# Two-layer transformer mixing gated delta rule, SSD, attention, and MLP

A Trainium2 kernel in Tile, and a series of changes to it. Each change is traced through the code, then its result is given.

Each of two layers projects 1280 tokens (256 context, 1024 latent) with weights split into high and low F32R parts. The projections go to DRAM records, which a gated delta-rule scan, a two-directional SSD and a windowed attention read; `ssd` and `att` store into blocks of `R["mix"]`, which an output projection and an MLP follow. `ssd` and `att` walk up to ten units of 128 tokens in two halves (`att` skips units 0 and 1 in the last layer), with `front(u + 1)` written before `back(u)`. The tensor engine multiplies and transposes through PSUM pools, of three slots each in `ssd` and `att`; the vector and scalar engines evacuate PSUM, and they and GPSIMD scale tiles in SBUF. Waits come from tile accesses, slots from per-tag counts, and `rank` sets the scheduling priority of each unit.

## The inputs

The reference program's inputs, by name, type and shape:

~~~text
x: float32 [1, 1024, 1024]
c: float32 [1, 1024]
ctx: float32 [1, 256, 1024]
c_ctx: float32 [1024]
w_ada: float32 [2, 1024, 6144]
b_ada: float32 [2, 6144]
norm_g: float32 [2, 4, 1024]
w_in: float32 [2, 1024, 3364]
w_out: float32 [2, 1024, 1024]
attn_sink: float32 [2, 4]
ssd_conv_w: float32 [2, 896, 5]
ssd_conv_b: float32 [2, 896]
ssd_A_log: float32 [2, 2, 6]
ssd_dt_bias: float32 [2, 2, 6]
ssd_D: float32 [2, 6]
ssd_norm_g: float32 [2, 384]
dn_conv_w: float32 [2, 1152, 5]
dn_A_log: float32 [2, 2, 6]
dn_dt_bias: float32 [2, 2, 6]
dn_norm_g: float32 [2, 64]
w_mlp1: float32 [2, 1024, 4096]
w_mlp2: float32 [2, 4096, 1024]
~~~

## The kernel

This version passes the check below. Parts that the changes do not touch are left out, as marked.

~~~python
from contextlib import ExitStack
import numpy as np
import concourse.bass as bass
import concourse.tile as tile
from concourse import mybir
from concourse._compat import with_exitstack
F32 = mybir.dt.float32
F32R = mybir.dt.float32r
BF16 = mybir.dt.bfloat16
AF = mybir.ActivationFunctionType
ALU = mybir.AluOpType
AX = mybir.AxisListType
MULT, ADD, SUB, MAX = ALU.mult, ALU.add, ALU.subtract, ALU.max
D = 1024
LT = 1024
LC = 256
T = LT + LC
KB = D // 128
DEPTH = 2
DFF = 4 * D
EPS = 1e-6
NU = T // 128
CHUNKS = ((0, 256), (256, 512), (768, 512))
REV = [1, 0] + list(range(9, 1, -1))
ORD = (list(range(NU)), REV)
NEG = -1.0e30
PRI = dict(z=(3000, 0), r=(0, 100), s=(0, 100), c=(-500, 20), a=(0, 100))
CN = ("ident", "ones", "uinc", "linc", "ustr", "lstr", "uinc64", "linc64", "perm", "tri", "ustr64", "lstr64", "pair", "neg", "amp", "amn")
NF = 10
MIX = [2, 3, 4, 5, 6, 7, 0, 1]
UB = ((0, 1, 2, 9, 3), (8, 4, 7, 5, 6))
UPOS = {u: (b, i) for b, us in enumerate(UB) for i, u in enumerate(us)}
def _consts():
    p = np.arange(128)[:, None]
    f = np.arange(128)[None, :]
    same = (p // 64) == (f // 64)
    c = {}
# ... lines 38 to 61 left out
def _rope():
# ... lines 63 to 73 left out
    return out
def _fm(w, cols):
    w = w[:, :, cols]
    n = w.shape[2] // 128
    return np.ascontiguousarray(w.reshape(DEPTH, KB, 128, n, 128).transpose(0, 3, 2, 1, 4))
def _rows(v):
    return np.broadcast_to(v.reshape(DEPTH, 1, -1), (DEPTH, 128, int(np.prod(v.shape[1:]))))
def _prep(i):
# ... lines 82 to 94 left out
    fm = np.concatenate([
# ... lines 96 to 98 left out
        a(2956, 3340), a(1408, 1792), a(384, 512)])
    o["winf"] = _fm(win, fm)
    g = win[:, :, np.concatenate([a(1792, 1804), a(3340, 3364)])]
    o["wing"] = g.reshape(DEPTH, KB, 128, 36).transpose(0, 2, 1, 3)
    o["wout"] = _fm(f["w_out"], a(D))[:, :, :, MIX]
    o["w1"] = _fm(f["w_mlp1"], a(DFF))
    o["w2"] = f["w_mlp2"].reshape(DEPTH, 8, 4, 128, KB, 128).transpose(0, 1, 4, 3, 2, 5)
    dcw = f["dn_conv_w"].reshape(DEPTH, 9, 128, 5)[:, [3, 4, 5, 0, 1, 2, 6, 7, 8]]
# ... lines 107 to 116 left out
def rfirst(c):
    return 3 - c if c < 4 else 23 - c
@with_exitstack
def kernel_body(ctx: ExitStack, tc: tile.TileContext, a: dict, out: bass.AP, dbg=None):
    nc = tc.nc
    V, S, G, P = nc.vector, nc.scalar, nc.gpsimd, nc.tensor
    PSUM = bass.MemoryType.PSUM
    dram = ctx.enter_context(tc.tile_pool(name="dram", bufs=1, space=bass.MemoryType.DRAM))
    cp = ctx.enter_context(tc.tile_pool(name="cp", bufs=1))
    mp = ctx.enter_context(tc.tile_pool(name="mp", bufs=1))
    cst = cp.tile([128, NF, 128], F32, name="cst")
    csrc = a["cst"].rearrange("p (n f) -> p n f", f=128)
    nc.sync.dma_start(out=cst, in_=csrc[:, :NF])
    C = {n: cst[:, i] for i, n in enumerate(CN[:NF])}
    identb = cp.tile([128, 128], BF16, name="identb")
    V.tensor_copy(out=identb, in_=C["ident"])
    CB, CR = {}, {}
    with tc.tile_pool(name="cs0", bufs=1) as c0:
        cs2 = c0.tile([128, len(CN) - NF, 128], F32, name="cs2")
        nc.sync.dma_start(out=cs2, in_=csrc[:, NF:])
        for i, n in enumerate(CN[NF:]):
            d_, dt_ = (CR, F32R) if i < 3 else (CB, BF16)
            d_[n] = cp.tile([128, 128], dt_, name="c" + n)
            V.tensor_copy(out=d_[n], in_=cs2[:, i])
    pair = CR["pair"].bitcast(F32)
    mhalf = cp.tile([128, 6], F32, name="mhalf")
    V.memset(mhalf, -0.5)
    epst = cp.tile([128, 1], F32, name="epst")
    V.memset(epst, EPS)
    sc = cp.tile([128, KB, 32], F32, name="sc")
    nc.sync.dma_start(out=sc, in_=a["cv"])
    S.activation(out=sc, in_=sc, func=AF.Silu)
    wp = ctx.enter_context(tc.tile_pool(name="wp", bufs=3))
    def split_w(src, eng, b=128):
        n = src.shape[1]
        raw = wp.tile([128, 512], F32, tag="raw", name="raw")
        nc.sync.dma_start(out=raw[:, :n], in_=src)
        wh = wp.tile([128, 512], F32R, tag="wh", name="wh", bufs=2)
        wl = wp.tile([128, 512], F32R, tag="wl", name="wl", bufs=2)
        S.copy(out=wh[:, :n], in_=raw[:, :n])
        eng.tensor_tensor(out=wl[:, :n], in0=raw[:, :n], in1=wh[:, :n].bitcast(F32), op=SUB)
        return [w[:, :n].rearrange("p (a b) -> p a b", b=b) for w in (wh, wl)]
# ... lines 159 to 168 left out
    def ada_init(l):
        mod = mp.tile([128, 48, 2], F32, tag=f"mod{l}", name=f"mod{l}")
        bt = mp.tile([128, 48], F32, tag=f"bada{l}", name=f"bada{l}")
        nc.sync.dma_start(out=bt, in_=a["bada"][l])
        ngt = mp.tile([128, 4, KB], F32, tag=f"ngt{l}", name=f"ngt{l}")
        nc.sync.dma_start(out=ngt, in_=a["ng"][l])
        V.tensor_scalar(out=ngt, in0=ngt, scalar1=-1.0, scalar2=None, op0=MULT)
        mods[l] = [mod, bt, ngt, {}, {}]
    def ada(l, g, ap_, pp, sbp=None):
        mod, bt, ngt, s1s, ggs = mods[l]
        ps = pp.tile([128, 512], F32, tag="aps", name="aps")
        for r in range(2):
            for k in range(KB):
                w = ap_.tile([128, 4, 256], F32, tag="aw", name="aw")
# ... lines 183 to 186 left out
        sb = sbp.tile([128, 512], F32, tag="t2", name="asb", bufs=4) if sbp else ap_.tile([128, 512], F32, tag="asb", name="asb", bufs=1)
        S.copy(out=sb, in_=ps)
        pt = pp.tile([128, 512], F32, tag="aps", name="apt")
# ... lines 190 to 197 left out
        if g in (0, 2):
            w_ = g // 2
            s1 = mp.tile([128, KB, 2], F32, tag=f"s1{w_}{l}", name=f"s1{w_}{l}")
# ... lines 201 to 204 left out
        if g in (1, 2):
            w_ = g - 1
            gg = mp.tile([128, KB, 2], F32, tag=f"gg{w_}{l}", name=f"gg{w_}{l}")
# ... lines 208 to 211 left out
    def nrsqrt(ps, n, scale, tile_):
        y = tile_("y")
        S.activation(out=y[:, :n], in_=ps[:, :n], func=AF.Abs_reciprocal_sqrt, scale=scale, bias=epst)
        h = tile_("h")
        S.activation(out=h[:, :n], in_=y[:, :n], func=AF.Square, scale=float(np.sqrt(0.5 * scale)))
        V.scalar_tensor_tensor(out=h[:, :n], in0=ps[:, :n], scalar=EPS / scale, in1=h[:, :n], op0=ADD, op1=MULT)
        V.scalar_tensor_tensor(out=y[:, :n], in0=h[:, :n], scalar=1.5, in1=y[:, :n], op0=SUB, op1=MULT)
        return y
    def rstd_of(src, n, tile_, pp):
# ... lines 221 to 230 left out
        ps = pp[0].tile([128, 512], F32, tag=pp[1], name="nps")
# ... lines 232 to 263 left out
    def mixer_params(l):
        t = mp.tile([128, 58], F32, tag="prm", name="prm")
        nc.sync.dma_start(out=t, in_=a["prm"][l])
        cw = mp.tile([128, 16, 5], F32, tag="cw", name="cw")
        nc.sync.dma_start(out=cw, in_=a["convw"][l])
        cb = mp.tile([128, 7], F32, tag="cb", name="cb")
        nc.sync.dma_start(out=cb, in_=a["convb"][l])
        sg = mp.tile([128, 3], F32, tag="sg", name="sg")
        nc.sync.dma_start(out=sg, in_=a["sng"][l])
        dg = mp.tile([128, 1], F32, tag="dg", name="dg")
        nc.sync.dma_start(out=dg, in_=a["dng"][l])
        ae = mp.tile([128, 24], F32, tag="ae", name="ae")
        S.activation(out=ae, in_=t[:, 24:48], func=AF.Exp)
        sk8 = mp.tile([128, 4], F32, tag="sk8", name="sk8")
        V.tensor_scalar(out=sk8, in0=t[:, 48:52], scalar1=8.0, scalar2=None, op0=MULT)
        return dict(dtb=t[:, 0:24], ae=ae, sink=t[:, 48:52], sk8=sk8, Dp=t[:, 52:58], cw=cw, cb=cb, sg=sg, dg=dg)
    def gates(l, ap_, pool, prm):
        raw = ap_
        x = pool.tile([128, NU, 24], F32, name="gx")
        V.tensor_tensor(out=x, in0=raw[:, :, 0:24], in1=prm["dtb"].unsqueeze(1).to_broadcast([128, NU, 24]), op=ADD)
        e = pool.tile([128, NU, 24], F32, name="ge")
        S.activation(out=e, in_=x, func=AF.Abs)
        S.activation(out=e, in_=e, func=AF.Exp, scale=-1.0)
        z = pool.tile([128, NU, 24], F32, name="gz")
# ... lines 288 to 290 left out
        w = pool.tile([128, NU, 24], F32, name="gw")
# ... lines 292 to 296 left out
        sp = mp.tile([128, NU, 24], F32, tag="sp", name="sp")
        V.scalar_tensor_tensor(out=sp, in0=x, scalar=0.0, in1=e, op0=MAX, op1=ADD)
        ag = mp.tile([128, NU, 24], F32, tag="ag", name="ag")
        V.scalar_tensor_tensor(out=ag, in0=sp, scalar=-1.0, in1=prm["ae"].unsqueeze(1).to_broadcast([128, NU, 24]), op0=MULT, op1=MULT)
        beta = mp.tile([128, NU, 12], F32, tag="beta", name="beta")
        S.activation(out=beta, in_=raw[:, :, 24:36], func=AF.Sigmoid)
        return sp, ag, beta
    def in_proj(l, hl, prm, R, es):
        last = l == DEPTH - 1
        ip = es.enter_context(tc.tile_pool(name=f"ip{l}", bufs=2))
        i1 = es.enter_context(tc.tile_pool(name=f"i1{l}", bufs=1))
        pp = es.enter_context(tc.tile_pool(name=f"ipp{l}", bufs=3, space=PSUM))
        Q = {}
        UB = [i1.tile([128, T + 6], F32, name=f"ub{j}") for j in range(2)]
# ... lines 311 to 314 left out
        def block(bi, ctxs=True):
            cis = [ci for ci in range(3) if ctxs or ci]
            pss = {ci: pp.tile([128, 512], F32, tag="ps", name="ps") for ci in cis}
            proj(a["winf"][l, bi], pss, hl, G)
            return [CHUNKS[ci] + (pss[ci],) for ci in cis]
        def pre_conv(bi, cis):
            pss = {ci: pp.tile([128, 512], F32, tag="ps", name="ps") for ci in cis}
            proj(a["winf"][l, bi], pss, hl, G)
            for ci in cis:
                t0, n = CHUNKS[ci]
                o = 2 + t0 + (2 if t0 >= LC else 0)
                S.copy(out=UB[bi % 2][:, o:o + n], in_=pss[ci][:, :n])
        def conv(bi, ctxs=True, skip=()):
            u = UB[bi % 2]
            pre_conv(bi, [ci for ci in range(3) if ci not in skip and (ctxs or ci)])
            s = ip.tile([128, T], F32, tag="sil", name="sil", bufs=2)
# ... lines 331 to 341 left out
        def to_tm(s, dst, more=None):
            for u0 in (0, 4, 8):
                n = min(4, NU - u0)
                ps = Q["p"].tile([128, 4, 128], F32, tag="pq", name="pq")
                for j in range(n):
                    P.transpose(out=ps[:, j], in_=s[:, (u0 + j) * 128:(u0 + j + 1) * 128], identity=C["ident"])
                st = ip.tile([128, 4, 128], F32, tag="st", name="st")
# ... lines 349 to 353 left out
        def l2n(s, scale, tp):
            for t0, n in CHUNKS:
                sq = tp.tile([128, 512], F32, tag="lsq", name="lsq", bufs=4)
                S.activation(out=sq[:, :n], in_=s[:, t0:t0 + n], func=AF.Square)
                ps = Q["p"].tile([128, 512], F32, tag="pq", name="pl")
                P.matmul(out=ps[:, :n], lhsT=pair, rhs=sq[:, :n], start=True, stop=True)
                r = nrsqrt(ps, n, 1.0, lambda nm: tp.tile([128, 512], F32, tag="lsq", name="l" + nm, bufs=4))
                V.scalar_tensor_tensor(out=s[:, t0:t0 + n], in0=s[:, t0:t0 + n], scalar=-scale, in1=r[:, :n], op0=MULT, op1=MULT)
        gr = R["gdn"]
        kqv = gr[:, :, 0:768].rearrange("u p (h k t) -> p h u k t", h=6, k=2)
        def put_kq(s, j, w):
            for hp in range(2):
                for cc in range(2):
                    nc.sync.dma_start(out=kqv[64 * cc:64 * cc + 64, 2 * j + hp, :, w],
                                      in_=s.rearrange("p (u c t) -> p u c t", c=2, t=64)[64 * hp:64 * hp + 64, :, cc])
        def gate_cols(gs, cis):
            pss = {ci: pp.tile([128, 512], F32, tag="ps", name="ps") for ci in cis}
# ... lines 371 to 378 left out
        def first(extra, setup):
            with ExitStack() as e1:
                tp = e1.enter_context(tc.tile_pool(name=f"tm{l}", bufs=1))
                Q["p"] = e1.enter_context(tc.tile_pool(name=f"ipa{l}", bufs=3, space=PSUM))
                raw = tp.tile([128, NU, 36], F32, name="rawg")
                gs = tp.tile([36, T], F32, name="gcol")
# ... lines 385 to 392 left out
                ps = Q["p"].tile([128, 512], F32, tag="pq", name="pst")
# ... lines 394 to 398 left out
                def put_kd(j, u0, n, st):
                    for d in range(2):
                        e = tp.tile([128, 4, 2, 64], F32, tag="kd", name="kd", bufs=2)
                        G.tensor_tensor(out=e[:, :n], in0=st[:, :n].rearrange("p u (h x) -> p u h x", h=2),
                                        in1=parts[2][:, d, u0:u0 + n, 2 * j:2 * j + 2].unsqueeze(3).to_broadcast([128, n, 2, 64]), op=MULT)
                        o = 768 + 768 * d + 128 * j
                        nc.sync.dma_start(out=gr[u0:u0 + n, :, o:o + 128].rearrange("u p f -> p u f"), in_=e[:, :n].rearrange("p u h x -> p u (h x)"))
# ... lines 406 to 419 left out
        def rest_v():
            for j in range(3):
                s = conv(6 + j)
                to_tm(s, lambda u0, n, j=j: gr[u0:u0 + n, :, 1152 + 128 * j:1280 + 128 * j].rearrange("u p f -> p u f"))
        def open_rest(es2):
            Q["p"] = es2.enter_context(tc.tile_pool(name=f"ipb{l}", bufs=1, space=PSUM))
        def rest():
# ... lines 427 to 440 left out
            for j in range(3):
                s = ip.tile([128, T], F32, tag="sil", name="zs", bufs=2)
# ... lines 443 to 447 left out
            s = ip.tile([128, T], F32, tag="sil", name="va", bufs=2)
# ... lines 449 to 451 left out
            for j in range(3):
                for t0, n, ps in block(16 + j, ctxs=j == 2 or not last):
                    if t0 < LC:
                        x = ps[:, :n]
                    else:
                        rope = ip.tile([128, 2, 512], F32, tag="sil", name="rope", bufs=2)
                        nc.sync.dma_start(out=rope, in_=a["rope"][:, :, t0 - LC:t0 - LC + n])
                        x = ip.tile([128, 512], F32, tag="st", name="rx")
                        S.copy(out=x, in_=ps)
                        rt = Q["p"].tile([128, 512], F32, tag="pq", name="rt")
                        P.matmul(out=rt, lhsT=C["perm"], rhs=x, start=True, stop=True)
                        y = ip.tile([128, 512], F32, tag="st", name="ry")
# ... lines 464 to 466 left out
                    t = ip.tile([128, 2, 512], F32R, tag="sil", name="athl", bufs=2)
# ... lines 468 to 481 left out
        def gate_z():
            for j in range(3):
                s = ip.tile([128, T], F32, tag="sil", name="zg", bufs=2)
                for t0, n, ps in block(19 + j, ctxs=not last):
                    S.activation(out=s[:, t0:t0 + n], in_=ps[:, :n], func=AF.Silu)
                t0 = LC if last else 0
                nc.sync.dma_start(out=R["zg"][j, :, t0:], in_=s[:, t0:])
        return first, open_rest, rest_v, rest, gate_z
    def gdn_setup(l, ag, beta, R, es, pp):
        gp1 = es.enter_context(tc.tile_pool(name=f"gp1{l}", bufs=1, side="right"))
        g = ag.rearrange("p u (w d h) -> p u w d h", w=2, d=2)[:, :, 1]
        bt = beta.rearrange("p u (d h) -> p u d h", d=2)
        gh = gp1.tile([128, NU, 2, 6], F32R, name="gh")
        V.tensor_copy(out=gh, in_=g)
        gl = gp1.tile([128, NU, 2, 6], F32, name="gl")
        V.tensor_tensor(out=gl, in0=g, in1=gh.bitcast(F32), op=SUB)
        def seg(lt, x):
            ps = pp.tile([128, 512], F32, tag="pq", name="seg")
            P.matmul(out=ps[:, :60], lhsT=lt, rhs=x, start=True, stop=True)
            return ps[:, :60].rearrange("p (u h) -> p u h", h=6)
        egt = gp1.tile([128, 6, 2, NU], F32, name="egt")
        edec = gp1.tile([128, 2, NU, 6], F32, name="edec")
        nbeta = gp1.tile([128, 2, 2, 32], F32, name="nbeta")
        egl = mp.tile([128, 2 * NU, 6], F32, tag="egl", name="egl")
        V.memset(nbeta, 0.0)
        for d in range(2):
# ... lines 508 to 512 left out
            for hf in range(2):
# ... lines 514 to 516 left out
                else:
                    et = gp1.tile([128, NU, 6], F32, tag="et", name="et")
# ... lines 519 to 524 left out
        ps = pp.tile([128, 512], F32, tag="pq", name="egT")
        P.transpose(out=ps[:120, :128], in_=egt.rearrange("p h d u -> p (h d u)"), identity=C["ident"])
        egs = gp1.tile([120, 128], F32, name="egs")
# ... lines 528 to 531 left out
    def gdn_local(l, parts, R, es):
        last = l == DEPTH - 1
        gh, gl, _, nbeta, _ = parts
        gp2 = es.enter_context(tc.tile_pool(name=f"gp2{l}", bufs=2, side="right"))
        pp = es.enter_context(tc.tile_pool(name=f"gpp{l}", bufs=4, space=PSUM, side="right"))
# ... lines 537 to 539 left out
        def step_of(d, u, c):
            ch = 2 * u + c
            return R["step"][ch if d == 0 else rfirst(ch)]
        def prep(u, Ls):
            skip = last and u < 2
            i = UPOS[u][1]
            kq = gp2.tile([128, 6, 2, 64], F32, tag="kq", name="kq", bufs=3)
            nc.sync.dma_start(out=kq, in_=R["gdn"][u][:, 0:768].rearrange("p (h k t) -> p h k t", h=6, k=2))
            eg = gp2.tile([128, 2, 384], F32, tag="kq", name="egr", bufs=3)
# ... lines 549 to 551 left out
            for d in range(2):
                for x in (gh.bitcast(F32), gl):
                    t = gp2.tile([128, 6, 64], F32R, tag="am", name="am", bufs=4)
# ... lines 555 to 557 left out
            for hh in range(2):
                ps = pp.tile([128, 512], F32, tag="pp", name="kk")
# ... lines 560 to 567 left out
            for d in range(2):
                ps = pp.tile([128, 512], F32, tag="pp", name="gD")
# ... lines 570 to 574 left out
            for d in range(2):
                E = gp2.tile([128, 6, 64], F32, tag="E", name="E")
                S.activation(out=E, in_=Dms[d], func=AF.Exp)
                L = Ls[d]
                st = gp2.tile([128, 3, 6, 64], F32, tag="st3", name="st3")
# ... lines 580 to 595 left out
        def invert(b, Ls):
            X = gp2.tile([128, 2, 32, 32], F32, tag="XX", name="XX", bufs=1)
            tmp = gp2.tile([128, 512], F32, tag="ti", name="ti", bufs=1)
            cas, cbs, sas, sbs = [], [], [], []
            for d in range(2):
                L = Ls[d]
# ... lines 602 to 608 left out
                B = gp2.tile([128, 32], F32, tag="Bi", name="Bi")
# ... lines 610 to 623 left out
            Xr = gp2.tile([128, 2, 32, 32], F32, tag="XX", name="Xr", bufs=1)
            for d in range(2):
                L, ca, cb = Ls[d], cas[d], cbs[d]
                Q = Xr[:, d]
# ... lines 628 to 631 left out
                for n0 in (0, 15):
                    ps = pp.tile([128, 512], F32, tag="pp", name="gQ")
# ... lines 634 to 641 left out
                for n0 in (0, 15):
                    ps = pp.tile([128, 512], F32, tag="pp", name="gT")
# ... lines 644 to 656 left out
        def prep_all(b):
            for d in range(2):
                t = gp2.tile([128, 32, 64], F32, tag="Lb", name="Lb", bufs=4)
                G.memset(t[:, 30:32], 0.0)
                Ls[d, b] = t
            for u in UB[b]:
                prep(u, (Ls[0, b], Ls[1, b]))
# ... lines 664 to 666 left out
    base = [0]
    def rank(kind, i):
        tc.cur_priority = base[0] + PRI[kind][0] + i * PRI[kind][1]
    def gdn_scan(l, egl, R, prm, es):
        last = l == DEPTH - 1
        gp1 = es.enter_context(tc.tile_pool(name=f"gc1{l}", bufs=1, side="right"))
        gp2 = es.enter_context(tc.tile_pool(name=f"gc2{l}", bufs=2, side="right"))
        gpc = es.enter_context(tc.tile_pool(name=f"gpc{l}", bufs=1, space=PSUM, side="right"))
        oacc = gp1.tile([128, NU, 6, 64], F32, name="oacc")
        def finish(u):
            sq = gp2.tile([128, 6, 64], F32, tag="osq", name="osq", bufs=1)
            S.activation(out=sq, in_=oacc[:, u], func=AF.Square)
            ss = gp2.tile([128, 6], F32, tag="oss", name="oss")
# ... lines 680 to 683 left out
            z = gp2.tile([128, 3, 128], F32, tag="oz", name="oz", bufs=1)
            nc.sync.dma_start(out=z, in_=R["zg"][:, :, u * 128:u * 128 + 128].rearrange("j p t -> p j t"))
            ps = gpc.tile([128, 512], F32, tag="ops", name="on")
# ... lines 687 to 691 left out
        def new_x():
            return gp2.tile([128, 2, 6, 64], F32, tag="X", name="X", bufs=3)
        X = new_x()
        V.memset(X, 0.0)
        for s in range(2 * NU):
# ... lines 697 to 701 left out
            r = gp2.tile([128, 4, 6, 64], F32, tag="stp", name="stp")
            nc.sync.dma_start(out=r[:, :nr], in_=R["step"][s][:, :nr * 384].rearrange("p (a h i) -> p a h i", a=nr, h=6))
            W = gp2.tile([128, 2, 6, 64], F32, tag="sW", name="sW")
            v = gp2.tile([128, 6, 64], F32, tag="sv", name="sv")
# ... lines 706 to 712 left out
            vps = gpc.tile([128, 512], F32, tag="vps", name="vps")
# ... lines 714 to 717 left out
            vd = gp2.tile([128, 6, 64], F32, tag="vd", name="vd", bufs=1)
            V.tensor_tensor(out=vd, in0=vp, in1=v, op=SUB)
            tps = gpc.tile([128, 512], F32, tag="vps", name="tps")
# ... lines 721 to 728 left out
            if not end:
                sps = gpc.tile([128, 512], F32, tag="vps", name="sps")
# ... lines 731 to 737 left out
            if not skip:
                ops = gpc.tile([128, 512], F32, tag="ops", name="ops")
# ... lines 740 to 750 left out
            X = nX
# ... lines 752 to 754 left out
    def ssd(l, sp, ag, R, prm, es):
        last = l == DEPTH - 1
        s1 = es.enter_context(tc.tile_pool(name=f"sd1{l}", bufs=1))
        s2 = es.enter_context(tc.tile_pool(name=f"sd2{l}", bufs=2))
        pp = es.enter_context(tc.tile_pool(name=f"spp{l}", bufs=3, space=PSUM))
# ... lines 760 to 762 left out
        def seg(mask, d):
            ps = pp.tile([128, 512], F32, tag="pp", name="sseg")
            P.matmul(out=ps[:, :60], lhsT=C[mask], rhs=a4[:, :, d], start=True, stop=True)
            return ps[:, :60].rearrange("p (u h) -> p u h", h=6)
        cum = s1.tile([128, 2, NU, 6], F32, name="cum")
        ea = s1.tile([128, 2, NU, 6], F32, name="ea")
        wst = s1.tile([128, 2, NU, 6], F32, name="wst")
        dec = s1.tile([128, 2, NU, 6], F32, name="dec")
# ... lines 771 to 776 left out
        ps = pp.tile([128, 512], F32, tag="pp", name="cumT")
        P.transpose(out=ps[:120, :128], in_=cum.rearrange("p d u h -> p (d u h)"), identity=C["ident"])
        cs = s1.tile([120, 128], F32, name="cumr")
# ... lines 780 to 782 left out
        Hr = s1.tile([128, NU, 6, 64], F32, name="Hr")
        V.memset(Hr[:, 1], 0.0)
        def state(d, u, xt, btm):
            xw = s2.tile([128, 6, 64], F32, tag="s15", name="xw", bufs=10)
            G.tensor_tensor(out=xw, in0=xt, in1=bc(wst[:, d, u]), op=MULT)
            ps = pp.tile([128, 512], F32, tag="pp", name="sst")
            for g_ in range(2):
                P.matmul(out=ps[:, g_ * 192:g_ * 192 + 192], lhsT=btm[:, g_], rhs=xw[:, 3 * g_:3 * g_ + 3], start=True, stop=True)
            return ps[:, :384].rearrange("p (h v) -> p h v", h=6)
        def reverse_step(o):
            u, nu = REV[o], REV[o + 1]
            rank("r", o)
            r = s2.tile([128, 640], F32, tag="sr1", name="sr1")
            nc.sync.dma_start(out=r, in_=R["ssd"][u][:, 0:640])
            st = state(1, u, r[:, 0:384].rearrange("p (h v) -> p h v", h=6), r[:, 384:640].rearrange("p (g n) -> p g n", g=2))
            t = s2.tile([128, 6, 64], F32, tag="s15", name="std", bufs=10)
            G.tensor_tensor(out=t, in0=Hr[:, u], in1=bc(dec[:, 1, u]), op=MULT)
            V.tensor_tensor(out=Hr[:, nu], in0=st, in1=t, op=ADD)
        def off(d, u, cfm, H):
            ps = pp.tile([128, 512], F32, tag="pp", name="sof")
            for g_ in range(2):
                P.matmul(out=ps[:, g_ * 192:g_ * 192 + 192], lhsT=cfm[:, g_], rhs=H[:, 3 * g_:3 * g_ + 3], start=True, stop=True)
            yo = s2.tile([128, 6, 64], F32, tag="s15", name="syo", bufs=10)
            V.tensor_tensor(out=yo, in0=ps[:, :384].rearrange("p (h v) -> p h v", h=6), in1=bc(ea[:, d, u]), op=MULT)
            return yo
        ssq = s1.tile([128, NU, 2], F32, name="ssq")
        Hf = s2.tile([128, 6, 64], F32, tag="Hf", name="Hf")
        V.memset(Hf, 0.0)
        held = {0: Hf}
        def front(u):
            rank("s", u)
            Hf = held.pop(u)
            skip = last and u < 2
            nrec = 640 if skip else 1152
            r = s2.tile([128, 1152], F32, tag="sr", name="sr", bufs=3)
            nc.sync.dma_start(out=r[:, :nrec], in_=R["ssd"][u][:, 0:nrec])
            xt = r[:, 0:384].rearrange("p (h v) -> p h v", h=6)
            btm = r[:, 384:640].rearrange("p (g n) -> p g n", g=2)
            res = None
            if not skip:
                bfm = r[:, 640:896].rearrange("p (g n) -> p g n", g=2)
                cfm = r[:, 896:1152].rearrange("p (g n) -> p g n", g=2)
                crow = [s2.tile([128, 6, 128], F32, tag="crow", name="crow", bufs=3) for d in range(2)]
                for d in range(2):
                    nc.gpsimd.dma_start(out=crow[d], in_=R["cum"].rearrange("(d u h) i -> d u h i", d=2, u=NU)[d, u].partition_broadcast(128))
                ps = pp.tile([128, 512], F32, tag="pp", name="sG")
                for g_ in range(2):
                    P.matmul(out=ps[:, g_ * 128:g_ * 128 + 128], lhsT=bfm[:, g_], rhs=cfm[:, g_], start=True, stop=True)
                Gm = []
                for mk in ("uinc", "linc"):
                    gm = s2.tile([128, 2, 128], F32, tag="gm", name="gm" + mk, bufs=2)
                    V.tensor_tensor(out=gm, in0=ps[:, :256].rearrange("p (g i) -> p g i", g=2),
                                    in1=C[mk].unsqueeze(1).to_broadcast([128, 2, 128]), op=MULT)
                    Gm.append(gm)
                yo = off(0, u, cfm, Hf)
                E = s2.tile([128, 6, 128], F32, tag="sE", name="sE", bufs=1)
                for d in range(2):
                    G.tensor_tensor(out=crow[d], in0=crow[d], in1=cum[:, d, u].unsqueeze(2).to_broadcast([128, 6, 128]), op=SUB)
                V.tensor_tensor(out=E, in0=crow[0], in1=crow[1], op=ALU.min)
                S.activation(out=E, in_=E, func=AF.Exp)
                M = s2.tile([128, 6, 128], F32, tag="sM", name="sM")
                G.tensor_tensor(out=M.rearrange("p (g h) i -> p g h i", g=2), in0=Gm[0].unsqueeze(2).to_broadcast([128, 2, 3, 128]),
                                in1=dt[:, u, 0].rearrange("p (g h) -> p g h", g=2).unsqueeze(3).to_broadcast([128, 2, 3, 128]), op=MULT)
                for h in range(6):
                    V.scalar_tensor_tensor(out=M[:, h], in0=Gm[1][:, h // 3], scalar=dt[:, u, 1, h:h + 1], in1=M[:, h], op0=MULT, op1=ADD)
                V.tensor_tensor(out=M, in0=M, in1=E, op=MULT)
                res = (xt, cfm, yo, M)
            if u < NU - 1:
                st = state(0, u, xt, btm)
                t = s2.tile([128, 6, 64], F32, tag="s15", name="std", bufs=10)
                G.tensor_tensor(out=t, in0=Hf, in1=bc(dec[:, 0, u]), op=MULT)
                nH = s2.tile([128, 6, 64], F32, tag="Hf", name="Hf")
                V.tensor_tensor(out=nH, in0=st, in1=t, op=ADD)
                held[u + 1] = nH
            return res
        def back(u, parts_):
            rank("s", u)
            xt, cfm, yo, M = parts_
            z = s2.tile([128, 384], F32, tag="s15", name="sz", bufs=10)
            nc.sync.dma_start(out=z, in_=R["ssd"][u][:, 1152:1536])
            yr = off(1, u, cfm, Hr[:, u])
            y = s2.tile([128, 6, 64], F32, tag="s15", name="sy", bufs=10)
            G.tensor_tensor(out=y, in0=xt, in1=bc(prm["Dp"]), op=MULT)
            for x in (yo, yr):
                G.tensor_tensor(out=y, in0=y, in1=x, op=ADD)
            yps = pp.tile([128, 512], F32, tag="pp", name="sy")
            for h in range(6):
                for k in (0, 64):
                    P.matmul(out=yps[k:k + 64, h * 64:h * 64 + 64], lhsT=M[:, h, k:k + 64], rhs=xt[:, h], start=True, stop=True,
                             tile_position=(0, k))
            V.tensor_tensor(out=y, in0=y, in1=yps[:, :384].rearrange("p (h v) -> p h v", h=6), op=ADD)
            gy = s2.tile([128, 2, 192], F32, tag="s15", name="gy", bufs=10)
            V.tensor_tensor(out=gy.rearrange("p g x -> p (g x)"), in0=y.rearrange("p h v -> p (h v)"), in1=z, op=MULT)
            for g_ in range(2):
                jk = s2.tile([128, 192], F32, tag="sjk", name="sjk", bufs=1)
                S.activation(out=jk, in_=gy[:, g_], func=AF.Square, accum_out=ssq[:, u, g_:g_ + 1])
            G.tensor_scalar(out=ssq[:, u], in0=ssq[:, u], scalar1=1.0 / 192, scalar2=EPS, op0=MULT, op1=ADD)
            G.tensor_tensor(out=ssq[:, u], in0=ssq[:, u], in1=mhalf[:, 0:2], op=ALU.pow)
            for g_ in range(2):
                S.mul(out=gy[:, g_], in_=gy[:, g_], mul=ssq[:, u, g_:g_ + 1])
            ps = pp.tile([128, 512], F32, tag="pp", name="syT")
            for j in range(3):
                P.transpose(out=ps[:, j * 128:j * 128 + 128], in_=gy.rearrange("p g x -> p (g x)")[:, j * 128:j * 128 + 128], identity=C["ident"])
            m = s2.tile([128, 3, 128], F32, tag="s15", name="smx", bufs=10)
            V.tensor_tensor(out=m, in0=ps[:, :384].rearrange("p (j t) -> p j t", j=3), in1=prm["sg"].unsqueeze(2).to_broadcast([128, 3, 128]), op=MULT)
            nc.sync.dma_start(out=R["mix"][2:5, :, u * 128:u * 128 + 128].rearrange("j p t -> p j t"), in_=m)
        behind = []
        for u in range(NU):
            for o in range(3 * u, min(3 * u + 3, NU - 1)):
                reverse_step(o)
            behind.append((u, front(u)))
            if len(behind) > 1:
                i, x = behind.pop(0)
                if x:
                    back(i, x)
        back(*behind[0])
    def att(l, R, prm, es):
        last = l == DEPTH - 1
        a2 = es.enter_context(tc.tile_pool(name=f"at2{l}", bufs=2))
        pp = es.enter_context(tc.tile_pool(name=f"atp{l}", bufs=3, space=PSUM))
        a1 = es.enter_context(tc.tile_pool(name=f"at1{l}", bufs=1))
        kf = a1.tile([128, 3, T], F32, name="attk")
        nc.sync.dma_start(out=kf, in_=R["attk"])
        kf = kf.bitcast(F32R)
        vt = a1.tile([128, NU, 128], F32, name="attv")
        nc.sync.dma_start(out=vt, in_=R["attv"])
        def front(u):
            rank("a", u)
            q = a2.tile([128, 4, 128], F32, tag="aq", name="aq")
            nc.sync.dma_start(out=q, in_=R["attq"][u])
            q = q.bitcast(F32R)
            if u < 2:
                segs = [(0, 256)]
                vts = [0, 1]
                masks = []
            else:
                lo_, hi_ = max(2, u - 1), min(NU - 1, u + 1)
                segs = [(lo_ * 128, (hi_ + 1 - lo_) * 128), (0, 256)]
                vts = list(range(lo_, hi_ + 1)) + [0, 1]
                masks = ([(0, "amp")] if u > 2 else []) + ([((hi_ - lo_) * 128, "amn")] if u < NU - 1 else [])
            nb = len(segs)
            nk = sum(n for _, n in segs)
            Pms = []
            mx = a2.tile([128, 4, 2], F32, tag="amx", name="amx")
            sm = a2.tile([128, 4, 2], F32, tag="asm", name="asm")
            nm4 = a2.tile([128, 4], F32, tag="anm", name="anm")
            es4 = a2.tile([128, 4], F32, tag="aes", name="aes")
            for h in range(4):
                gq = h // 2
                hs = slice(64 * gq, 64 * gq + 64)
                pss = []
                for b, (s0, n) in enumerate(segs):
                    ps = pp.tile([128, 512], F32, tag="pp", name="asc")
                    pss.append(ps)
                    mk = masks if b == 0 else []
                    P.matmul(out=ps[:, :n], lhsT=q[:, h], rhs=kf[:, gq, s0:s0 + n], start=True, stop=False, skip_group_check=True)
                    P.matmul(out=ps[:, :n], lhsT=q[hs, h], rhs=kf[hs, 2, s0:s0 + n], start=False, stop=not mk, skip_group_check=True)
                    for c0, nm in mk:
                        P.matmul(out=ps[:, c0:c0 + 128], lhsT=identb, rhs=CB[nm], start=False, stop=True, skip_group_check=True)
                    V.tensor_reduce(out=mx[:, h, b:b + 1], in_=ps[:, :n], axis=AX.X, op=MAX)
                if nb == 2:
                    V.tensor_tensor(out=mx[:, h, 0:1], in0=mx[:, h, 0:1], in1=mx[:, h, 1:2], op=MAX)
                V.tensor_scalar(out=nm4[:, h:h + 1], in0=mx[:, h, 0:1], scalar1=prm["sk8"][:, h:h + 1], scalar2=-0.125, op0=MAX, op1=MULT)
                c0 = 0
                Pm = a2.tile([128, 640], F32, tag="aP", name="aP", bufs=8)
                Pms.append(Pm)
                for b, (_, n) in enumerate(segs):
                    S.activation(out=Pm[:, c0:c0 + n], in_=pss[b][:, :n], func=AF.Exp, scale=0.125, bias=nm4[:, h:h + 1],
                                 accum_out=sm[:, h, b:b + 1])
                    c0 += n
            V.tensor_tensor(out=es4, in0=prm["sink"], in1=nm4, op=ADD)
            S.activation(out=es4, in_=es4, func=AF.Exp)
            for b in range(nb):
                V.tensor_tensor(out=es4, in0=es4, in1=sm[:, :, b], op=ADD)
            V.reciprocal(out=es4, in_=es4)
            return Pms, es4, nk, vts
        def back(u, parts_):
            rank("a", u)
            Pms, es4, nk, vts = parts_
            for h in range(4):
                S.mul(out=Pms[h][:, :nk], in_=Pms[h][:, :nk], mul=es4[:, h:h + 1])
            ops = pp.tile([128, 512], F32, tag="pp", name="aop")
            nkb = nk // 128
            for s0 in range(0, nkb, 2):
                n = min(2, nkb - s0)
                PTs = []
                for g in range(2):
                    ps = pp.tile([128, 512], F32, tag="pp", name="apT")
                    PT = a2.tile([128, 2, 256], F32, tag="aPT", name="aPT", bufs=4)
                    for j in range(n):
                        for h in range(2):
                            o = (2 * j + h) * 128
                            P.transpose(out=ps[:, o:o + 128], in_=Pms[2 * g + h][:, (s0 + j) * 128:(s0 + j) * 128 + 128], identity=C["ident"])
                    S.copy(out=PT[:, :n], in_=ps[:, :n * 256].rearrange("p (j x) -> p j x", j=n))
                    PTs.append(PT)
                for j in range(n):
                    for g in range(2):
                        P.matmul(out=ops[64 * g:64 * g + 64, :256], lhsT=vt[:, vts[s0 + j], 64 * g:64 * g + 64], rhs=PTs[g][:, j],
                                 start=(s0 + j == 0), stop=(s0 + j == nkb - 1), tile_position=(0, 64 * g))
            m = a2.tile([128, 2, 128], F32, tag="amix", name="amix")
            S.copy(out=m, in_=ops[:, :256].rearrange("p (h t) -> p h t", h=2))
            for g in range(2):
                nc.sync.dma_start(out=R["mix"][g].rearrange("(h d) t -> d h t", h=2)[:, :, u * 128:u * 128 + 128], in_=m[64 * g:64 * g + 64])
        behind = []
        for u in range(2 if last else 0, NU):
            behind.append((u, front(u)))
            if len(behind) > 1:
                back(*behind.pop(0))
        back(*behind[0])
    hd = {0: a["hT"]}
    for l in range(2):
        hd[l, "m"] = dram.tile([KB, 128, T], F32, name=f"hm{l}")
        if l < DEPTH - 1:
            hd[l + 1] = dram.tile([KB, 128, T], F32, name=f"hl{l}")
    R = []
    for l in range(DEPTH):
        R.append(dict(
            gdn=dram.tile([NU, 128, 1920], F32, name=f"rg{l}"),
            step=dram.tile([2 * NU, 128, 1920], F32, name=f"rt{l}"),
            egr=dram.tile([2 * NU, 2, 6, 64], F32, name=f"re{l}"),
            ssd=dram.tile([NU, 128, 1536], F32, name=f"rs{l}"),
            cum=dram.tile([2 * NU * 6, 128], F32, name=f"rc{l}"),
            attq=dram.tile([NU, 128, 4, 128], F32, name=f"rq{l}"),
            attk=dram.tile([128, 3, T], F32, name=f"rk{l}"),
            attv=dram.tile([128, NU, 128], F32, name=f"rv{l}"),
            zg=dram.tile([3, 128, T], F32, name=f"rz{l}"),
            mix=dram.tile([KB, 128, T], F32, name=f"rm{l}")))
    HL = {}
    def open_hl(i):
        for n in (512, 256):
            HL[n] = hls.enter_context(tc.tile_pool(name=f"hl{n}_{i}", bufs=1))
    def hilo(ci):
        n = CHUNKS[ci][1]
        return [HL[n].tile([128, KB, n], F32R, tag=f"t{n}", name=f"t{x}{n}", bufs=4 if n == 512 else 2) for x in "hl"]
    hls = ExitStack()
    open_hl(0)
    for l in range(DEPTH):
        ada_init(l)
    ahl = {}
    with tc.tile_pool(name="n0", bufs=2) as npool, tc.tile_pool(name="n0p", bufs=2, space=PSUM) as npp, \
            tc.tile_pool(name="adaw", bufs=5) as ap_, tc.tile_pool(name="adap", bufs=2, space=PSUM) as app:
        hs = {}
        nt = lambda nm: npool.tile([128, 512], F32, tag="na" if nm == "acc" else "nt", name="n" + nm, bufs=2 if nm == "acc" else 8)
        for ci, (t0, n) in enumerate(CHUNKS):
            h = npool.tile([128, KB, n], F32, tag=f"h{n}", name="h0", bufs=n // 256)
# ... lines 1028 to 1042 left out
    for l in range(DEPTH):
# ... lines 1044 to 1047 left out
        with ExitStack() as e2:
            first, open_rest, rest_v, rest, gate_z = in_proj(l, ahl, prm, r, e2)
            def extra(es_):
                ap_ = es_.enter_context(tc.tile_pool(name=f"adaw{l}", bufs=3))
                app = es_.enter_context(tc.tile_pool(name=f"adap{l}", bufs=1, space=PSUM))
                return lambda g_: ada(l, g_, ap_, app)
            with ExitStack() as e3:
                sp, ag, beta, parts = first(extra, lambda ag, beta, pp: gdn_setup(l, ag, beta, r, e3, pp))
# ... lines 1056 to 1060 left out
            base[0] = tc.cur_priority
            rank("z", 0)
            gate_z()
            gdn_scan(l, parts[4], r, prm, es_scan)
        hls.close()
        with ExitStack() as e2:
            ssd(l, sp, ag, r, prm, e2)
# ... lines 1068 to 1070 left out
        if dbg is not None:
            for k in ("mix",):
                if f"{k}{l}" in dbg:
                    nc.sync.dma_start(out=dbg[f"{k}{l}"][:, :, 256 * l:], in_=r[k][:, :, 256 * l:])
        hls = ExitStack()
        open_hl(l + 1)
        mhl = {}
        passes = [[1], [2]] if last else [[1], [2, 0]]
        LOW = 40000
        with ExitStack() as es:
            hp = es.enter_context(tc.tile_pool(name=f"mh{l}", bufs=5))
            rp = es.enter_context(tc.tile_pool(name=f"mr{l}", bufs=2))
            yp = es.enter_context(tc.tile_pool(name=f"my{l}", bufs=1, side="right"))
            pp = es.enter_context(tc.tile_pool(name=f"mpx{l}", bufs=3, space=PSUM))
            py = es.enter_context(tc.tile_pool(name=f"mpy{l}", bufs=3, space=PSUM))
            npps = [(es.enter_context(tc.tile_pool(name=f"mnp{l}", bufs=1, space=PSUM)), "nps")] * 2
            def scratch(pool, acc, n):
                return lambda nm: pool.tile([128, 256], F32, tag="na" if nm == "acc" else "nt", name="n" + nm,
                                            bufs=acc if nm == "acc" else n)
            nts = [scratch(rp, 3, 8)] * 2
            def new_y(ci):
                n = CHUNKS[ci][1]
                return yp.tile([128, KB, n], F32, tag=f"y{n}", name="y", bufs=n // 256)
# ... lines 1094 to 1103 left out
            def aside(fn, low):
                p = tc.cur_priority
                if low:
                    tc.cur_priority = p + LOW
                fn()
                if low:
                    tc.cur_priority = p
            def subs(ci, fine):
                n = CHUNKS[ci][1]
                return [(ci, o, 256) for o in range(0, n, 256)] if fine else [(ci, 0, n)]
            def resid(src, t0, n, pool, tag):
                t = pool.tile([128, KB, n], F32, tag=tag, name="res", bufs=2 if tag == "y512" else 1)
                nc.sync.dma_start(out=t, in_=src[:, :, t0:t0 + n].rearrange("k p t -> p k t"))
                return t
            def norm_mid(sub, ys):
                ci, o, n = sub
                t0 = CHUNKS[ci][0] + o
                y, c = ys[ci][:, :, o:o + n], int(ci == 0)
                postnorm(l, 0, y, c, resid(hd[l], t0, n, hpool, "hts"), nts[0], npps[0])
                nc.sync.dma_start(out=hd[l, "m"][:, :, t0:t0 + n].rearrange("k p t -> p k t"), in_=y)
                prenorm(l, 1, y, c, *[x[:, :, o:o + n] for x in mhl[ci]], nts[0], npps[0])
# ... lines 1125 to 1136 left out
            hpool = ea.enter_context(tc.tile_pool(name=f"mhtm{l}", bufs=1))
            mx = {ci: load_mix(ci) for ci in passes[0]}
            for pi, ps_ in enumerate(passes):
                ys = {ci: new_y(ci) for ci in ps_}
                for m in range(KB):
                    pss = {ci: pp.tile([128, 512], F32, tag="pu", name="po") for ci in ps_}
# ... lines 1143 to 1148 left out
                def mid(ys=ys, ps_=ps_):
                    for ci in ps_:
                        mhl[ci] = hilo(ci)
                        for sub in subs(ci, True):
                            norm_mid(sub, ys)
# ... lines 1154 to 1156 left out
            if not last:
                ap_ = ea.enter_context(tc.tile_pool(name=f"adawm{l}", bufs=2))
                app = es.enter_context(tc.tile_pool(name=f"adapm{l}", bufs=1, space=PSUM))
            for pi, ps_ in enumerate(passes):
                ys = {ci: new_y(ci) for ci in ps_}
                hid = {}
                def up(blk):
                    pss = {ci: pp.tile([128, 512], F32, tag="pu", name="pu") for ci in ps_}
                    proj(a["w1"][l, blk], pss, mhl, V)
                    for ci in ps_:
                        n = CHUNKS[ci][1]
                        ps = pss[ci]
                        rl = rp.tile([128, 512], F32, tag="rl", name="rl", bufs=2)
                        S.activation(out=rl[:, :n], in_=ps[:, :n], func=AF.Relu)
                        V.scalar_tensor_tensor(out=rl[:, :n], in0=ps[:, :n], scalar=0.0, in1=rl[:, :n], op0=MAX, op1=MULT)
                        hh = hp.tile([128, n], F32R, tag=f"hh{n}", name="hh")
                        hl = hp.tile([128, n], F32R, tag=f"hl{n}", name="hl")
# ... lines 1174 to 1176 left out
                def down(g, parts, eng=V):
                    for m in range(KB):
                        wh, wl = split_w(a["w2"][l, g, m].rearrange("p k f -> p (k f)"), eng)
                        for ci, o, n in parts:
                            ps = py.tile([128, 512], F32, tag="pd", name="pd")
# ... lines 1182 to 1205 left out
                def end(ys=ys, ps_=ps_, pi=pi):
                    res = {2: resid(hd[l, "m"], *CHUNKS[2], yp, "y512")} if pi == 1 else {}
                    for ci in ps_:
                        for sub in subs(ci, True):
                            norm_end(sub, ys, res)
                if pi == 0:
# ... lines 1212 to 1214 left out
                    if last:
                        app = es.enter_context(tc.tile_pool(name=f"adapm{l}", bufs=1, space=PSUM))
                    npps[1] = (app, "aps")
                    nts[1] = scratch(es.enter_context(tc.tile_pool(name=f"mns{l}", bufs=1)), 2, 8)
# ... lines 1219 to 1224 left out
    hls.close()
def build(nc, a, out, dbg=None):
    with tile.TileContext(nc, schedule_with_timeline_sim=True) as tc:
        kernel_body(tc, a, out, dbg)
def kernel(**inputs):
# ... lines 1230 to 1233 left out
    for name, v in _prep(inputs).items():
        arrays[f"in_{name}_dram"] = v
        aps[name] = nc.dram_tensor(f"in_{name}_dram", v.shape, mybir.dt.from_np(v.dtype), kind="ExternalInput").ap()
    out = nc.dram_tensor("out_0_dram", (KB, 128, LT), F32, kind="ExternalOutput").ap()
# ... lines 1238 to 1242 left out
~~~

## The check

Each version is built for the chip and then run in the instruction-level simulator with its race detector on. The run must end, and the outputs must be finite and agree with the reference within bounds. A version can fail by a data race (a PSUM bank conflict among them), a semaphore race, a deadlock, NaN or inf, wrong values, a read of memory that it has not written, or a refusal by the build. The simulator fills memory that was never written with NaN and refuses most reads of bytes that still belong to an earlier tile. Tile gives a tile its slot at its first write; tiles of one tag take their slots in the order in which the code first writes them, while other ready work may be reordered; a deadlock over slots is found when the kernel is built.

## Change 1, to the kernel above

This one passes the check and is taken as given; a later change starts from it.

~~~diff
--- before.py
+++ after.py
@@ -24,7 +24,7 @@
 REV = [1, 0] + list(range(9, 1, -1))
 ORD = (list(range(NU)), REV)
 NEG = -1.0e30
-PRI = dict(z=(3000, 0), r=(0, 100), s=(0, 100), c=(-500, 20), a=(0, 100))
+PRI = dict(z=(3000, 0), r=(0, 100), s=(2000, 100), c=(2000, 50), a=(2000, 200))
 CN = ("ident", "ones", "uinc", "linc", "ustr", "lstr", "uinc64", "linc64", "perm", "tri", "ustr64", "lstr64", "pair", "neg", "amp", "amn")
 NF = 10
 MIX = [2, 3, 4, 5, 6, 7, 0, 1]
@@ -830,7 +830,7 @@
                     P.matmul(out=ps[:, g_ * 128:g_ * 128 + 128], lhsT=bfm[:, g_], rhs=cfm[:, g_], start=True, stop=True)
                 Gm = []
                 for mk in ("uinc", "linc"):
-                    gm = s2.tile([128, 2, 128], F32, tag="gm", name="gm" + mk, bufs=2)
+                    gm = s2.tile([128, 2, 128], F32, tag="gm", name="gm" + mk, bufs=3)
                     V.tensor_tensor(out=gm, in0=ps[:, :256].rearrange("p (g i) -> p g i", g=2),
                                     in1=C[mk].unsqueeze(1).to_broadcast([128, 2, 128]), op=MULT)
                     Gm.append(gm)
@@ -1008,14 +1008,11 @@
             zg=dram.tile([3, 128, T], F32, name=f"rz{l}"),
             mix=dram.tile([KB, 128, T], F32, name=f"rm{l}")))
     HL = {}
-    def open_hl(i):
-        for n in (512, 256):
-            HL[n] = hls.enter_context(tc.tile_pool(name=f"hl{n}_{i}", bufs=1))
     def hilo(ci):
         n = CHUNKS[ci][1]
-        return [HL[n].tile([128, KB, n], F32R, tag=f"t{n}", name=f"t{x}{n}", bufs=4 if n == 512 else 2) for x in "hl"]
+        return [HL["p"].tile([128, KB, n], F32R, tag=f"t{n}", name=f"t{x}{n}", bufs=4 if n == 512 else 2) for x in "hl"]
     hls = ExitStack()
-    open_hl(0)
+    HL["p"] = hls.enter_context(tc.tile_pool(name="hl0", bufs=1))
     for l in range(DEPTH):
         ada_init(l)
     ahl = {}
@@ -1073,7 +1070,7 @@
                 if f"{k}{l}" in dbg:
                     nc.sync.dma_start(out=dbg[f"{k}{l}"][:, :, 256 * l:], in_=r[k][:, :, 256 * l:])
         hls = ExitStack()
-        open_hl(l + 1)
+        HL["p"] = hls.enter_context(tc.tile_pool(name=f"hl{l + 1}", bufs=1))
         mhl = {}
         passes = [[1], [2]] if last else [[1], [2, 0]]
         LOW = 40000
~~~

## Change 2, on top of change 1

~~~diff
--- before.py
+++ after.py
@@ -830,7 +830,7 @@
                     P.matmul(out=ps[:, g_ * 128:g_ * 128 + 128], lhsT=bfm[:, g_], rhs=cfm[:, g_], start=True, stop=True)
                 Gm = []
                 for mk in ("uinc", "linc"):
-                    gm = s2.tile([128, 2, 128], F32, tag="gm", name="gm" + mk, bufs=3)
+                    gm = s2.tile([128, 2, 128], F32, tag="gm", name="gm" + mk, bufs=2)
                     V.tensor_tensor(out=gm, in0=ps[:, :256].rearrange("p (g i) -> p g i", g=2),
                                     in1=C[mk].unsqueeze(1).to_broadcast([128, 2, 128]), op=MULT)
                     Gm.append(gm)
~~~

The change lowers the slot count of tag `gm` in `ssd`'s `front` from three to two. Two things are to be checked: whether both `gm` tiles of one `front(u)` can be live together and be released by the writes of `M` before the next unit needs them, and whether a `gm` waiting for a slot, with `sG` held in `pp`, leaves that release able to proceed.

One `front(u)` writes two `gm` tiles. The first is read by one `G.tensor_tensor` into `M`, the second by six `V.scalar_tensor_tensor` calls into `M[:, h]`, and nothing later reads either. Both are live together, which takes two slots. In code order both are finished inside `front(u)`, before the `gm` tiles of `front(u + 1)` are first written, so two slots cover the tag.

When `gm` of unit u + 1 waits, `sG` of that unit holds one of the three `pp` slots. The release needs the writes of `M` for unit u, and these write no `pp` tile. They need one of two `sM` slots, which `back(u - 2)` frees. That call stands before `front(u)`, so its `pp` tiles (`sof`, `sy`, `syT`) are first written before `sG` of units u and u + 1 and cannot queue behind them.

Priorities do not alter the first-write order within a tag, so no circle forms. The tag also shrinks by 1024 bytes a partition relative to the version it starts from.

Verdict: it passes the check.

Result: the version passed the check.

## Change 3, on top of change 2

~~~diff
--- before.py
+++ after.py
@@ -944,7 +944,7 @@
                     V.tensor_tensor(out=mx[:, h, 0:1], in0=mx[:, h, 0:1], in1=mx[:, h, 1:2], op=MAX)
                 V.tensor_scalar(out=nm4[:, h:h + 1], in0=mx[:, h, 0:1], scalar1=prm["sk8"][:, h:h + 1], scalar2=-0.125, op0=MAX, op1=MULT)
                 c0 = 0
-                Pm = a2.tile([128, 640], F32, tag="aP", name="aP", bufs=8)
+                Pm = a2.tile([128, 640], F32, tag="aP", name="aP", bufs=7)
                 Pms.append(Pm)
                 for b, (_, n) in enumerate(segs):
                     S.activation(out=Pm[:, c0:c0 + n], in_=pss[b][:, :n], func=AF.Exp, scale=0.125, bias=nm4[:, h:h + 1],
~~~

The change lowers the slot count of tag `aP` in `att` from eight to seven, while `front(u + 1)` still precedes `back(u)` in the code. Two things are to be checked: whether the last `Pm` of `front(u + 1)` can get a slot from the tiles `back(u)` reads, and whether the `asc` tiles held meanwhile leave `back(u)` enough `pp` slots for `apT` and `aop`.

Seven `aP` slots meet eight `Pm` tiles wherever `front(u + 1)` completes before `back(u)`. With units 0 and 1 as u, `nkb` is 2: all transposes of `back(u)` precede the first matmul into `aop` and can pass through a single free `pp` slot, so their `Pm` tiles are released. Unit 2 has 256 window keys and 256 context keys, `nkb` is 4, and its four `Pm` are read again at `s0 = 2`. Three `Pm` of unit 3 fill the tag, and the fourth can only follow those reads.

Head 3 of unit 3 has two segments, hence two `asc` tiles, each held until an `Exp` that writes the missing `Pm`. In `pp`, the first writes after them are `apT`, `apT`, `aop`, then `apT` of `s0 = 2`. The first two are copied out and freed; `aop` stays until the accumulation ends. With two `asc` and `aop`, all three slots are held when the third `apT` asks.

That `apT` would release the `Pm`, the `Pm` would release `asc`, and `asc` would release the slot for `apT`. Since `PRI` cannot reorder first writes within a tag, the build deadlocks.

Verdict: it deadlocks.

Result: the version deadlocked.

~~~text
DeadlockException: Deadlock detected!
Tile prm_18912 (needed by I-18913, InstDMACopy from kernel.py::266) is waiting for a slot of tag 'prm' (without tag= or offset=, a tile's tag is its name) of pool 'mp' (bufs=1); all of that tag's slots are held by prm_460.
Tile wh_9377 (needed by I-9379, InstTensorCopy from kernel.py::156) is waiting for a slot of tag 'wh' (without tag= or offset=, a tile's tag is its name) of pool 'wp' (bufs=2); all of that tag's slots are held by wh_9295, wh_9313.
Tile raw_9431 (needed by I-9432, InstDMACopy from kernel.py::153) is waiting for a slot of tag 'raw' (without tag= or offset=, a tile's tag is its name) of pool 'wp' (bufs=3); all of that tag's slots are held by raw_9375, raw_9393, raw_9413.
[cut]
~~~

## Change 4, on top of change 2

~~~diff
--- before.py
+++ after.py
@@ -906,7 +906,7 @@
         kf = kf.bitcast(F32R)
         vt = a1.tile([128, NU, 128], F32, name="attv")
         nc.sync.dma_start(out=vt, in_=R["attv"])
-        def front(u):
+        for u in range(2 if last else 0, NU):
             rank("a", u)
             q = a2.tile([128, 4, 128], F32, tag="aq", name="aq")
             nc.sync.dma_start(out=q, in_=R["attq"][u])
@@ -944,7 +944,7 @@
                     V.tensor_tensor(out=mx[:, h, 0:1], in0=mx[:, h, 0:1], in1=mx[:, h, 1:2], op=MAX)
                 V.tensor_scalar(out=nm4[:, h:h + 1], in0=mx[:, h, 0:1], scalar1=prm["sk8"][:, h:h + 1], scalar2=-0.125, op0=MAX, op1=MULT)
                 c0 = 0
-                Pm = a2.tile([128, 640], F32, tag="aP", name="aP", bufs=8)
+                Pm = a2.tile([128, 640], F32, tag="aP", name="aP", bufs=5)
                 Pms.append(Pm)
                 for b, (_, n) in enumerate(segs):
                     S.activation(out=Pm[:, c0:c0 + n], in_=pss[b][:, :n], func=AF.Exp, scale=0.125, bias=nm4[:, h:h + 1],
@@ -955,12 +955,11 @@
             for b in range(nb):
                 V.tensor_tensor(out=es4, in0=es4, in1=sm[:, :, b], op=ADD)
             V.reciprocal(out=es4, in_=es4)
-            return Pms, es4, nk, vts
-        def back(u, parts_):
-            rank("a", u)
-            Pms, es4, nk, vts = parts_
             for h in range(4):
-                S.mul(out=Pms[h][:, :nk], in_=Pms[h][:, :nk], mul=es4[:, h:h + 1])
+                if h % 2:
+                    V.tensor_scalar(out=Pms[h][:, :nk], in0=Pms[h][:, :nk], scalar1=es4[:, h:h + 1], scalar2=None, op0=MULT)
+                else:
+                    S.mul(out=Pms[h][:, :nk], in_=Pms[h][:, :nk], mul=es4[:, h:h + 1])
             ops = pp.tile([128, 512], F32, tag="pp", name="aop")
             nkb = nk // 128
             for s0 in range(0, nkb, 2):
@@ -983,12 +982,6 @@
             S.copy(out=m, in_=ops[:, :256].rearrange("p (h t) -> p h t", h=2))
             for g in range(2):
                 nc.sync.dma_start(out=R["mix"][g].rearrange("(h d) t -> d h t", h=2)[:, :, u * 128:u * 128 + 128], in_=m[64 * g:64 * g + 64])
-        behind = []
-        for u in range(2 if last else 0, NU):
-            behind.append((u, front(u)))
-            if len(behind) > 1:
-                back(*behind.pop(0))
-        back(*behind[0])
     hd = {0: a["hT"]}
     for l in range(2):
         hd[l, "m"] = dram.tile([KB, 128, T], F32, name=f"hm{l}")
~~~

The change merges `front` and `back` of `att` into one loop over `u`, cuts the `aP` slots from eight to five, and scales odd heads on the vector engine. Two things are to be checked: whether five `aP` slots and three `pp` slots let each unit finish before the next needs theirs, and whether all four `Pms` are scaled by the finished `es4` before the transposes read them.

Within one unit, `pp` tiles are first written as `asc` by head, then two `apT`, then `aop`, then the `apT` of later `s0` steps. A head has at most two `asc`, freed by its `Exp` calls. Afterwards `aop` holds one slot and two remain for `apT`, each freed by `S.copy` into `PT`. Every `asc` of the next unit comes after all of these in the tag's order, so it cannot take a slot they need. A unit has four `Pm`; the fifth slot serves head 0 of the next unit, and head 1 waits for transposes that depend on no later tile. Five and three slots are enough.

`V.reciprocal(out=es4, in_=es4)` precedes all four scalings. Heads 0 and 2 use `S.mul`, heads 1 and 3 `V.tensor_scalar`, with the same factor `es4[:, h:h + 1]`, on separate tiles. The Trainium skill's page "VectorE: DVE Perf Modes" says the pipeline drain does not protect a same-engine read after write; the tracked access to `es4` supplies the semaphore wait here. The transposes read the same `Pms` tiles later, so they wait for both engines.

Verdict: it passes the check.

Result: the version passed the check.
